# A change to a kernel

A Trainium2 kernel in raw Bass. Each change is traced through the code before it is run; then its result is given, and at the end why.

## The inputs

From the reference program:

~~~python
D_MODEL = 1024
BATCH = 1
SEQ = 256
DEPTH = 2
HEAD_DIM = 64
A_Q_HEADS = 8
A_KV_HEADS = 2
A_BLOCK = 128
WINDOW = 128
ROPE_THETA = 10000.0
B_HEADS = 8
GRID_W = 64
NA_MAX_KH = 8
NA_KW = 16
NA_QBLOCK_W = 16
NA_SPAN_W = 2 * NA_KW
A_Q_DIM = A_Q_HEADS * HEAD_DIM
A_KV_DIM = A_KV_HEADS * HEAD_DIM
B_DIM = B_HEADS * HEAD_DIM
ATTN_IN = A_Q_DIM + 2 * A_KV_DIM + 3 * B_DIM
ATTN_OUT = A_Q_DIM + B_DIM
SSM_D_INNER = 2 * D_MODEL
SSM_HEAD_DIM = 64
SSM_HEADS = SSM_D_INNER // SSM_HEAD_DIM
SSM_GROUPS = 8
SSM_STATE = 128
SSM_CONV = 5
SSM_CHUNK = 128
SSM_CONV_DIM = SSM_D_INNER + 2 * SSM_GROUPS * SSM_STATE
SSM_IN = SSM_D_INNER + SSM_CONV_DIM + 2 * SSM_HEADS
D_FF = 4 * D_MODEL
DN_ALPHA = (2 * DEPTH) ** 0.25
DN_BETA = (8 * DEPTH) ** -0.25
LN_EPS = 1e-5
RMS_EPS = 1e-5
NEG_INF = -1e30
N_ATTN_LAYERS = (DEPTH + 1) // 2
N_SSM_LAYERS = DEPTH // 2
EPS = 1e-6
BLOCK_Q = 128
RET_HEADS = 4
RET_DK = 64
RET_DV = 128
RET_CHUNK = 128
FOX_HEADS = 4
FOX_DH = 128
MLA_HEADS = 4
def setup_inputs(seed=0):
    out = dict(first_inputs(seed))
    for name, value in second_inputs(seed + 1).items():
        if name != "x":
            out[name + "_2"] = value
    return out
def setup_inputs(seed=0):
    import zlib
    import numpy as np
    out = dict(_drawn_inputs(seed))
    spreads = {}
    factors = {'attn_sink': 8.0,
     'attn_rpb': 5.934,
     'ssm_conv_b': 3.34,
     'ssm_D': 3.925,
     'mla_q_norm_g_2': 8.0,
     'mla_kv_norm_g_2': 5.379,
     'gate_b_2': 8.0,
     'router_grp_b_2': 5.941,
     'router_exp_b_2': 8.0}
    for name, (base, spread) in spreads.items():
        noise = np.random.default_rng([zlib.crc32(name.encode()), seed]).standard_normal(out[name].shape)
        drawn = base * np.exp(spread * noise) if base else spread * noise
        out[name] = __import__('jax').numpy.asarray(drawn.astype(out[name].dtype))
    for name, factor in factors.items():
        out[name] = (out[name] * factor).astype(out[name].dtype)
    return out
~~~

## The kernel

This version passes the check below. Parts that the changes do not touch are left out, as marked.

~~~python
from contextlib import ExitStack
import numpy as np
import concourse.bass as bass
from concourse import mybir
F32 = mybir.dt.float32
I32 = mybir.dt.int32
ALU = mybir.AluOpType
ACT = mybir.ActivationFunctionType
AX = mybir.AxisListType.X
P = 128
T = 256
D = 1024
NEG = -1e30
NRING = 4
SLAB = 4096
NE = 32
CAP = 64
ALPHA = float(4 ** 0.25)
# ... lines 19 to 26 left out
    def at(self, *key):
        if self.counting:
            return []
        return self.known[key]
class Counted:
    def then_inc(self, sem, n=1):
        return self
# ... lines 34 to 39 left out
class Engine:
# ... lines 41 to 45 left out
    def wait_ge(self, *events):
        need = {}
        for ev in events:
            for sem, value in ev if isinstance(ev, list) else [ev] if ev else []:
                need[sem] = max(need.get(sem, 0), value)
        for sem, value in need.items():
            if self.past.get(sem, 0) < value:
                self.past[sem] = value
                self.e.wait_ge(self.sems[sem], value)
    def then_inc(self, ins, *keys):
        self.n[self.sem] = self.n.get(self.sem, 0) + 1
        ins.then_inc(self.sems[self.sem], 1)
        ev = (self.sem, self.n[self.sem])
        for key in keys:
            self.board.put(key if isinstance(key, tuple) else (key,), ev)
        return ev
# ... lines 62 to 65 left out
        for key in keys:
            self.board.put(key if isinstance(key, tuple) else (key,), ev)
        return ev
    def mm(self, o, lhsT, rhs, start, stop):
        return self.e.matmul(o, lhsT=lhsT, rhs=rhs, start=start, stop=stop, skip_group_check=True)
# ... lines 71 to 74 left out
    def ts(self, o, i, s1, s2, op0, op1=None):
        if s2 is None:
            return self.e.tensor_scalar(o, i, s1, None, op0)
        return self.e.tensor_scalar(o, i, s1, s2, op0, op1)
    def stt(self, o, i0, s, i1, op0, op1):
        return self.e.scalar_tensor_tensor(out=o, in0=i0, scalar=s, in1=i1, op0=op0, op1=op1)
    def tt(self, o, a, b, op):
        return self.e.tensor_tensor(o, a, b, op)
# ... lines 83 to 90 left out
class Places:
# ... lines 92 to 96 left out
        self.turn = list(range(n))
        self.tenant = [None] * n
    def take(self, key, hold=False):
# ... lines 100 to 102 left out
        was, self.tenant[i], self.home[key] = self.tenant[i], key, i
        return i, was
    def drop(self, key):
        self.turn.append(self.home[key])
# ... lines 107 to 123 left out
def build(nc, d, out, consts):
    with ExitStack() as ctx:
        board = Board()
        at = board.at
        def sb(name, shape, dt=F32):
            return ctx.enter_context(nc.sbuf_tensor(name, shape, dt))
        psb = [ctx.enter_context(nc.psum_tensor(f"ps{i}", [P, 512], F32))[:, :] for i in range(8)]
        banks = Places(psb)
        ringt = sb("ring", [P, NRING * SLAB])
        X = sb("X", [P, 2, D])[:, :, :]
        XTGB = sb("XTGB", [P, SLAB])[:, :]
# ... lines 135 to 144 left out
        ASZ = 29008
# ... lines 146 to 155 left out
        for name in ("x0", "x1", "aq0", "aq1", "aq2", "aq3", "ident", "rope", "consts", "c", "pos", "gb", "sink", "ssmp", "late", "keep", "half0", "half1", "ada_b", "cols", "mod", "gate_b",
                     "fox_fb", "mla_g", "abias", "router_b", "rw", "srow", "se0", "se1", "se2", "out"):
            sems[name] = ctx.enter_context(nc.semaphore("s_" + name))
        for i in range(NRING + 5):
            sems[f"ring{i}"] = ctx.enter_context(nc.semaphore(f"s_ring{i}"))
        for e in ("pe", "act", "dve", "pool"):
            for st in STAGES:
                sems[f"{e}_{st}"] = ctx.enter_context(nc.semaphore(f"s_{e}_{st}"))
        for e in ("pe", "act", "pool"):
            for l in range(2):
                sems[f"{e}_gen{l}"] = ctx.enter_context(nc.semaphore(f"s_{e}_gen{l}"))
        for l in range(2):
            for j in range(3):
                sems[f"gen{l}_w{j}"] = ctx.enter_context(nc.semaphore(f"s_gen{l}_w{j}"))
            sems[f"gen{l}_x"] = ctx.enter_context(nc.semaphore(f"s_gen{l}_x"))
        ring = Places(slots + [None, None, XTGB, arena.ap[:, ASZ - 2 * SLAB:ASZ - SLAB], arena.ap[:, ASZ - SLAB:]])
        ring.begin(NRING)
        shape = {}
        def load(sp, key, src, kc, n, hold=False):
            i, was = ring.take(key, hold)
            if was is not None:
                sp.wait_ge(at("free", was))
            shape[key] = (kc, n)
            sp.landed(sp.e.dma_start(ring.bufs[i][:, 0:kc * n], src), f"ring{i}", ("w", key))
        def slab(sp, key, name, off, kc, n, hold=False):
            load(sp, key, d[name][off:off + P * kc * n].rearrange("(p f) -> p f", p=P), kc, n, hold)
        def slabs_in_halves(sp, keys, name, offs, kc, n):
            place = {}
            for h in range(2):
                for j, (key, off) in enumerate(zip(keys, offs)):
                    if h == 0:
                        place[key], was = ring.take(key)
                        if was is not None:
                            sp.wait_ge(at("free", was))
# ... lines 190 to 194 left out
        def weights(key):
            kc, n = shape[key]
            return ring.of(key)[:, 0:kc * n].rearrange("p (c n) -> p c n", c=kc)
        def bank(pe, *key, hold=False):
            i, was = banks.take(key, hold)
            if was is not None:
                pe.wait_ge(at("read", *was))
            return psb[i]
        def ps_of(*key):
            return banks.of(key)
        def bcast(src):
            return src.partition_broadcast(P)
        def gemm_t1(pe, key, s, n, t, ready=None, kcs=8, xt=XT, mid=None):
            w = weights(s)
            ps = bank(pe, *key, t)
            pe.wait_ge(at("w", s), None if callable(ready) else ready)
            for c in range(kcs):
                if mid and c == kcs - 2:
                    mid()
                if callable(ready) and c % 2 == 0:
                    pe.wait_ge(ready(c))
                ins = pe.mm(ps[:, 0:n], xt[:, c, t * P:(t + 1) * P], w[:, c, 0:n], c == 0, c == kcs - 1)
            pe.then_inc(ins, (*key, t), *([("free", s)] if t else []))
        def gemm_t(pe, key, s, n, by_t=None, kcs=8, xt=XT):
            for t in range(2):
                gemm_t1(pe, key, s, n, t, by_t[t] if by_t else None, kcs, xt)
        def gemm_f(pe, key, s, nf, kcs=8, xt=XT, also=None, mid=None):
            w = weights(s)
            for f in range(0, nf, 2):
                ps = bank(pe, *key, f // 2)
                pe.wait_ge(at("w", s), also)
                for j in range(2):
                    if mid and f == nf - 2 and j == 1:
                        mid()
# ... lines 229 to 231 left out
                pe.then_inc(ins, (*key, f // 2), *([("free", s)] if f == nf - 2 else []))
        def two(ps):
            return ps.rearrange("p (a b) -> p a b", a=2)
        def turn(pe, key, t, src_of, n, *events):
            for c0 in range(0, n, 4):
                ps = bank(pe, *key, t, c0)
                pe.wait_ge(*[ev(c0) if callable(ev) else ev for ev in events])
# ... lines 239 to 250 left out
        def turn_rows(pe, n, t, rows, *events):
            v = rows.rearrange("p t (q c) -> p t q c", c=8)
            turn(pe, ("xt", n), t, lambda c: v[:, t, :, c], 8, *events)
        def rows_turned(e, n, t):
            turned(e, ("xt", n), t, XT, 8, ("XT", n, t))
        def rows_turned_act(act, n, t, g, b, *events):
            act.wait_ge(at("xt", n, t, 0), *events)
            for c in range(4):
                ins = act.act(XT[:, c, t * P:(t + 1) * P], ps_of("xt", n, t, 0)[:, c * P:(c + 1) * P], ACT.Identity,
                              scale=g[:, c:c + 1], bias=b[:, c:c + 1])
# ... lines 261 to 263 left out
        def rows_turned_dve(v, n, t, g, b, *events):
            v.wait_ge(at("xt", n, t, 4), *events)
            for c in range(4, 8):
                ins = v.ts(XT[:, c, t * P:(t + 1) * P], ps_of("xt", n, t, 4)[:, (c - 4) * P:(c - 3) * P], g[:, c:c + 1],
                           b[:, c:c + 1], ALU.mult, ALU.add)
                if c == 5:
                    v.then_inc(ins, ("XT two", n, t, 4))
            v.then_inc(ins, ("XT", n, t), ("XT two", n, t, 6), ("read", "xt", n, t, 4))
# ... lines 272 to 283 stand in the diff
        gcol = small[:, 256:288].rearrange("p (l a c) -> p l a c", l=2, a=2)
        rcol = [small[:, 384 + 16 * l:400 + 16 * l].rearrange("p (a c) -> p a c", a=2) for l in range(2)]
        rgain = small[:, 416:432].rearrange("p (l c) -> p l c", l=2)
# ... lines 287 to 296 stand in the diff
            v.wait_ge(at("rstd", n, t))
            return v.then_inc(v.ts(X[:, t, :], X[:, t, :], lmv[:, t, 0:1], lrs[:, t:t + 1], ALU.subtract, ALU.mult),
                              ("x", n, t))
        def norm_rows(v, n, t, gbk, *events):
            v.wait_ge(at("x", n, t), gbk, *events)
            k = v.then_inc(v.tt(X[:, t, :], X[:, t, :], GB[:, 0, :], ALU.mult))
            v.wait_ge(k)
            return v.then_inc(v.tt(X[:, t, :], X[:, t, :], GB[:, 1, :], ALU.add), ("x gb", n, t))
# ... lines 305 to 332 left out
        def in_sp(sp):
            sp.landed(sp.e.dma_start(X[:, 0, :], d["x"][0:P, :]), "x0", ("x0", 0))
            sp.landed(sp.e.dma_start(C["ident"], d["const_ident"]), "ident", "ident")
            sp.landed(sp.e.dma_start(X[:, 1, :], d["x"][P:T, :]), "x1", ("x0", 1))
# ... lines 337 to 366 left out
        csil = small[:, 52:60]
# ... lines 368 to 402 left out
        def attn_pe(pe):
            pe.stage("attn")
            w = weights("aq")
            for t in range(2):
# ... lines 407 to 411 left out
                pe.then_inc(ins, ("aq", t), *([("free", "aq")] if t else []))
# ... lines 413 to 416 left out
            def proj(j):
# ... lines 418 to 426 left out
                pe.then_inc(ins, ("ab", j), *([("free", s)] if j in (3, 7, 9) else []))
            def out_a(q):
# ... lines 429 to 434 left out
                pe.then_inc(ins, ("ao a", q), *([("free", "ao0")] if q == 3 else []))
            def out_b(q, cs, before_2=None):
                w = weights("ao1")
                pe.wait_ge(at("w", "ao1"))
# ... lines 439 to 445 left out
                if cs[-1] == 3 and n == 1:
                    pe.then_inc(ins, ("ao", t), *([("free", "ao1")] if t else []))
# ... lines 448 to 505 left out
        def attn_act(act):
            act.stage("attn")
            act.wait_ge(at("c"))
            act.then_inc(act.act(csil, small[:, 44:52], ACT.Silu), "csil")
# ... lines 510 to 557 left out
        def attn_dve(v):
# ... lines 559 to 575 left out
            def scores(h):
# ... lines 577 to 585 left out
                k = v.then_inc(v.stt(s, ps_of("as", h), 0.125, bias, ALU.mult, ALU.add), ("read", "as", h))
# ... lines 587 to 589 left out
                if h < 8:
                    k = v.then_inc(v.ts(sm[:, 0:2], sm[:, 0:2], sinkb[:, h:h + 1], None, ALU.max))
                    v.wait_ge(k)
                v.then_inc(v.ts(sm[:, 2:4], sm[:, 0:2], -1.0, None, ALU.mult), ("amax", h))
            def normalise(h):
# ... lines 595 to 601 left out
                for t in range(2):
                    v.then_inc(v.ts(p_[:, t * T:(t + 1) * T], p_[:, t * T:(t + 1) * T], sm[:, 8 + t:9 + t], None,
                                    ALU.mult), ("ap", h))
            for i in range(AP):
                for h in (2 * i, 2 * i + 1):
# ... lines 607 to 633 stand in the diff
                    o = slice(32 * j, 32 * j + 3)
                    v.then_inc(v.tt(modc[l][o, :], ps_of("ada", l)[o, :], ab[o, :], ALU.add), ("modc", l),
# ... lines 636 to 642 stand in the diff
                for j in range(4):
                    ins = pe.mm(ps[32 * j:32 * j + 3, :], C["e12"][:, 11 - r:14 - r], acc[(4 * r + j) % 8], r == 0, r == 2)
                pe.then_inc(ins, ("ada mm", l, r))
                if r == 2:
                    banks.drop(("ada", l))
        def ada_b_pool(pool, l, ab):
            rows = d["ada_b"][12 * l:12 * l + 12, :].rearrange("(r j) n -> j r n", j=4)
# ... lines 650 to 668 stand in the diff
        def mlp_pe(pe, l, n, hT, h0, acc, turn_0, sA, sB):
            for s in range(8):
                if s == 0:
                    for t in range(2):
                        gemm_t1(pe, ("m1", l, s), ("m1", l, s), 512, t, lambda c: at("XT two", n, t, c),
                                mid=None if t else lambda: turn_rows(pe, n, 1, X, at("x", n, 1)))
                else:
                    ada_pe(pe, l, s, acc)
                    gemm_f(pe, ("m1", l, s), ("m1", l, s), 4, mid=(lambda: ada_pe(pe, l, 8, acc)) if s == 7 else None)
# ... lines 678 to 725 stand in the diff
                act.then_inc(act.act(h0[:, t, :], ps_of("m1", l, 0, t), ACT.Relu), ("relu 0", l, t),
                             ("read", "m1", l, 0, t))
            for s in range(1, 8):
                for fp in range(2):
                    act.wait_ge(at("m1", l, s, fp))
                    act.then_inc(act.act(hT[:, 4 * s + 2 * fp:4 * s + 2 * fp + 2, :], two(ps_of("m1", l, s, fp)),
                                         ACT.Relu), ("relu", l, s, fp), ("read", "m1", l, s, fp))
                if s == 1:
                    for t in range(2):
                        act.wait_ge(at("h0", l, t, 0))
                        act.then_inc(act.act(hT[:, 0:4, t * P:(t + 1) * P],
# ... lines 737 to 739 left out
            act.then_inc(act.cp(sU, ps_of("P", l, 1)), ("P1", l), ("read", "P", l, 1))
        def block_sums(v, l, s, hT, sA, sB):
            a11, a12, a21, a22 = blocks_a(hT, s)
            b11, b12, b21, b22 = blocks_b(l, s)
            s1, s2, s3, s4_ = sA[s % 2]
            t1, t2, t3, t4 = sB
# ... lines 746 to 752 left out
            k = v.then_inc(v.tt(s2, s1, a11, ALU.subtract), ("S", l, s))
            v.then_inc(v.tt(s3, a11, a21, ALU.subtract), ("S", l, s))
            v.wait_ge(k)
            v.then_inc(v.tt(s4_, a12, s2, ALU.subtract), ("S", l, s))
            v.wait_ge(at("w", ("m2", l, s)), at("P done", l, s - 1, 5) if s else at("ada mm", l, 2))
            k1 = v.then_inc(v.tt(t1, b12, b11, ALU.subtract), ("T", l, s, 5))
            if s:
                v.wait_ge(at("P done", l, s - 1, 7))
            v.then_inc(v.tt(t3, b22, b12, ALU.subtract), ("T", l, s, 7))
# ... lines 762 to 789 stand in the diff
                    ada_dve(v, l, s, acc, ab)
                    block_sums(v, l, 0, hT, sA, sB)
                for fp in range(2 if s else 0):
                    h = hT[:, 4 * s + 2 * fp:4 * s + 2 * fp + 2, :]
                    v.wait_ge(at("relu", l, s, fp))
                    v.then_inc(v.tt(h, h, h, ALU.mult), ("h", l, s))
                if s < 7:
                    if l and s == 1:
                        gain_dve(v, 0)
                    ada_dve(v, l, s, acc, ab)
            for s in range(1, NS):
                block_sums(v, l, s, hT, sA, sB)
# ... lines 802 to 809 left out
        acc0 = [arena.get(512) for _ in range(8)]
# ... lines 811 to 814 left out
        sU0 = arena.get(512)
# ... lines 816 to 832 left out
        def gain_dve(v, l):
            for j in range(2):
                g = mcol[l][:, 1 + 3 * j, :]
                v.wait_ge(at("mcol", l), at("lncol"))
                v.then_inc(v.stt(g, g, 1.0, gcol[:, l, j, :], ALU.add, ALU.mult), ("gain", l))
# ... lines 838 to 845 left out
        def mlp0_pe(pe):
            pe.stage("mlp0")
            mlp_pe(pe, 0, 1, hT0, h00, acc0, lambda: turn_rows(pe, 2, 0, X, at("x", 2, 0)), sA0, sB0)
        def mlp0_act(act):
            act.stage("mlp0")
            mlp_act(act, 0, hT0, h00, sU0)
            for t in range(2):
                norm_turned_act(act, 2, t)
        def mlp0_dve(v):
            v.stage("mlp0")
# ... lines 856 to 864 stand in the diff
        zT = arena.get(16, T)
        xcT = arena.get(32, T)
        xF = arena.get(2, 2048)
# ... lines 868 to 891 left out
        SP = 16
        def ssm_sp(sp):
            for s in (4, 5, 6, 7, 8, 9, 10, 11, 0, 1, 2, 3):
                slab(sp, ("sw", s), "ssm_w_in", s * P * SLAB, 8, 512)
                if s == 4:
                    slab(sp, "sdt", "ssm_w_dt", 0, 8, 64)
            for s in range(4):
                slab(sp, ("so", s), "ssm_w_out", s * P * SLAB, 4, 1024)
        def ssm_pool(pool):
# ... lines 901 to 916 left out
            for i in range(SP):
                if i >= 3:
                    pool.wait_ge(at("sy", i - 3))
# ... lines 920 to 925 left out
        def z_chunk(pe, f):
# ... lines 927 to 932 left out
            pe.then_inc(ins, ("z", f), *([("free", s)] if f % 4 == 3 else []))
        def so_part(pe, s, q):
# ... lines 935 to 937 left out
            pe.wait_ge(at("w", ("so", s)), at("yn", 2 * s), at("yn", 2 * s + 1))
# ... lines 939 to 941 left out
            if q == 3:
                pe.then_inc(ins, ("free", ("so", s)), *([("so", 1)] if s == 3 else []))
            elif s == 3 and q == 1:
                pe.then_inc(ins, ("so", 0))
        def ssm_pe(pe):
# ... lines 947 to 969 left out
            for t in range(2):
                gemm_t1(pe, ("st",), ("sw", 4), 512, t, lambda c: at("XT two", 2, t, c))
                if t == 0:
                    turn_rows(pe, 2, 1, X, at("x", 2, 1))
# ... lines 974 to 997 left out
            def apply(i):
                E = s_E[i % 3]
                ps = bank(pe, "sy", i)
                pe.wait_ge(at("E", i), at("xFB", i // 4))
                for k, (x, s, l0, l1, e0) in enumerate(((xF, 0, 0, T, 0), (xF, 1, P, T, 640), (xB, 0, 0, P, 512),
                                                        (xB, 1, 0, T, 256))):
                    for o in range(2):
# ... lines 1005 to 1011 stand in the diff
                pe.then_inc(pe.mm(ps[:, 0:T], C["ones"], xcT[:, 2 * g, :], True, True), ("sn", g))
            for f in range(4):
                z_chunk(pe, f)
            for i in range(SP + 5):
                if i % 2 == 0 and i < SP:
                    cb_group(i // 2)
                if 2 <= i < SP + 2:
# ... lines 1019 to 1023 left out
                elif i < 16:
                    so_part(pe, 0, i - 12)
                elif i < 19:
# ... lines 1027 to 1030 left out
            turn_rows(pe, 3, 0, X, at("x", 3, 0))
            so_part(pe, 3, 3)
            for q in range(4):
                banks.drop(("so", q))
        def ssm_act(act):
# ... lines 1036 to 1044 left out
            for n, i in enumerate(CONV):
# ... lines 1046 to 1052 left out
                for q in range(2):
                    act.then_inc(act.act(v_[:, q, :], u[:, q, 0:T], ACT.Identity, scale=prm[:, f0 + q, 0:1],
# ... lines 1055 to 1063 left out
                if n == 8:
                    act.wait_ge(at("arow mm"))
                    act.then_inc(act.cp(arow[0:32, :], ps_of("arow")[0:32, 0:T]), "arow", ("read", "arow"))
                    act.then_inc(act.act(arow[32:64, :], ps_of("arow")[32:64, 0:T], ACT.Copy, scale=-1.0), "arow",
# ... lines 1068 to 1083 left out
            def norm_b(g):
                r = xcT[:, 2 * g, :]
                act.wait_ge(at("sn", g))
                k = act.then_inc(act.act(r, ps_of("sn", g)[:, 0:T], ACT.Ln, scale=1.0 / 256, bias=epst),
                                 ("read", "sn", g))
                act.wait_ge(k)
                act.then_inc(act.act(r, r, ACT.Exp, scale=-0.5), ("yr", g))
# ... lines 1091 to 1104 left out
        def ssm_dve(v):
            v.stage("ssm")
            v.wait_ge(at("XT", 2, 1), at("ssmp"))
            def conv(n, i):
                u, v_ = s_u[n % 2], s_v[n % 2]
                for q in range(2):
                    f = 2 * i + q
                    v.wait_ge(at("conv0", i, q))
                    for c in range(1, 5):
                        k = v.then_inc(v.stt(v_[:, q, :], u[:, q, c:c + T], prm[:, f, c:c + 1], v_[:, q, :], ALU.mult,
# ... lines 1115 to 1128 left out
            k = v.then_inc(v.ts(aa, dtt, -1.0, None, ALU.mult))
            v.wait_ge(k)
            v.then_inc(v.tt(aa, aa, dtt, ALU.min), "dt min")
            for n, i in enumerate(CONV):
                conv(n, i)
                if n == 2:
                    v.wait_ge(at("dt log"))
                    k1 = v.then_inc(v.stt(dtt, dtt, 0.0, aa, ALU.max, ALU.add))
                    v.wait_ge(at("a exp"))
                    k2 = v.then_inc(v.ts(ang, ang, -1.0, None, ALU.mult))
                    v.wait_ge(k1, k2)
                    v.then_inc(v.tt(aa, dtt, ang.unsqueeze(1).to_broadcast([P, 2, 64]), ALU.mult), "a")
                if n == 8:
                    v.wait_ge(at("acol mm"))
                    ps = ps_of("acol")[:, 0:P].rearrange("p (t d h) -> p t d h", t=2, d=2)
                    v.then_inc(v.ts(ncol, ps[:, :, 0, :], -1.0, None, ALU.mult), "cols", ("read", "acol"))
                    k = v.then_inc(v.cp(bcol, ps[:, :, 1, :]), "cols", ("read", "acol"))
                    v.wait_ge(k, at("cols"), at("arow mm"))
                    v.then_inc(v.tt(scol, bcol, ncol, ALU.subtract), "scol")
# ... lines 1148 to 1155 left out
            def least(i):
                E = s_E[i % 3]
                v.wait_ge(at("rows", i), at("scol"))
                for o in range(2):
                    h = 2 * i + o
                    v.then_inc(v.stt(E[:, o, 0:P], E[:, o, T:384], scol[:, 0, h:h + 1], E[:, o, 0:P], ALU.add,
                                     ALU.min), ("least", i))
                    v.then_inc(v.stt(E[:, o, 384:512], E[:, o, P:T], scol[:, 1, h:h + 1], E[:, o, 384:512],
                                     ALU.subtract, ALU.min), ("least", i))
# ... lines 1165 to 1174 left out
            def skip(f):
                v.wait_ge(at("sy", f))
                v.then_inc(v.stt(xcT[:, f, :], xcT[:, f, :], dd[:, f:f + 1], ps_of("sy", f)[:, 0:T], ALU.mult, ALU.add),
                           ("read", "sy", f), ("y", f))
# ... lines 1179 to 1186 left out
            def norm_c(g):
                v.wait_ge(at("yr", g))
                for f in (2 * g, 2 * g + 1):
# ... lines 1190 to 1195 stand in the diff
                        cb_group(i // 2)
                if 1 <= i <= SP:
                    weigh(i - 1)
                if 2 <= i < SP + 2:
                    skip(i - 2)
                if i >= 3 and i % 2 == 1 and (i - 3) // 2 < 8:
# ... lines 1202 to 1207 stand in the diff
                norm_turned(v, 3, t)
            norm_rows_all(v, 3, at("gb", "ln3"))
        arena.pos = 0
# ... lines 1211 to 1218 left out
        hrows = arena.get(2, D)
# ... lines 1220 to 1224 left out
        acc1 = [arena.get(512) for _ in range(8)]
# ... lines 1226 to 1229 left out
        sU1 = arena.get(512)
        assert arena.pos <= ASZ - SLAB
        sA1, sB1 = strassen_places(acc_at, h0_at, ab_at)
        rs2 = small[:, 60:62]
        def square_act(act, n, t, hh, x, *events):
            act.wait_ge(*events)
            act.then_inc(act.act(hh[:, t, :], x[:, t, :], ACT.Square, acc=rs2[:, t:t + 1]), ("sq", n, t))
        def rms_var(v, n, t):
            v.wait_ge(at("sq", n, t))
            v.then_inc(v.ts(rs2[:, t:t + 1], rs2[:, t:t + 1], 1.0 / D, 1e-6, ALU.mult, ALU.add), ("var", n, t))
        def rms_rows(e, n, t, hh, x, c0=0, c1=8):
            e.wait_ge(at("rstd", n, t))
            o = hh[:, t, :].rearrange("p (c q) -> p q c", c=8)[:, :, c0:c1]
            i = x[:, t, :].rearrange("p (q c) -> p q c", c=8)[:, :, c0:c1]
            if e.name == "act":
                ins = e.act(o, i, ACT.Copy, scale=rs2[:, t:t + 1])
            else:
                ins = e.ts(o, i, rs2[:, t:t + 1], None, ALU.mult)
            e.then_inc(ins, *[("hh", n, t, c) for c in range(c0, c1, 4)])
        def turn_chunks(pe, n, t, hh):
            turn(pe, ("xt", n), t, lambda c: hh[:, t, c * P:(c + 1) * P], 8, lambda c0: at("hh", n, t, c0))
# ... lines 1251 to 1274 left out
        def mlp1_pe(pe):
            pe.stage("mlp1")
            mlp_pe(pe, 1, 3, hT1, h01, acc1, lambda: turn_chunks(pe, 5, 0, hrows), sA1, sB1)
        def mlp1_act(act):
# ... lines 1279 to 1281 left out
            act.wait_ge(at("angle"))
            act.then_inc(act.act(sv[:, :, 32:64], rA, ACT.Sin), "sin")
            act.wait_ge(at("angle+"))
            act.then_inc(act.act(cv[:, :, 0:32], rA, ACT.Sin), "cos")
# ... lines 1286 to 1291 stand in the diff
            v.wait_ge(at("XT", 3, 1), at("pos"), at("consts"))
            k = v.then_inc(v.cp(posf, posi))
            v.wait_ge(k)
            for t in range(2):
                k = v.then_inc(v.ts(rA[:, t, :], C["inv"], posf[:, t:t + 1], None, ALU.mult))
            MAGIC = 12582912.0
            v.wait_ge(k)
            k = v.then_inc(v.ts(rB, rA, float(1.0 / (2 * np.pi)), MAGIC, ALU.mult, ALU.add))
            v.wait_ge(k)
            k = v.then_inc(v.ts(rB, rB, MAGIC, None, ALU.subtract))
            for cst in (6.28125, 0.0019350051879882812, 3.019916050995584e-07):
                v.wait_ge(k)
                k = v.then_inc(v.stt(rA, rB, -cst, rA, ALU.mult, ALU.add))
            PI = 3.1415925
            v.wait_ge(k)
            v.then_inc(v.ts(rA, rA, PI, -PI, ALU.min, ALU.max), "angle")
# ... lines 1308 to 1310 left out
            v.then_inc(v.ts(sv[:, :, 0:32], sv[:, :, 32:64], -1.0, None, ALU.mult), "rope2")
            k = v.then_inc(v.ts(rA, rA, float(np.pi / 2), None, ALU.add))
            v.wait_ge(k)
            k = v.then_inc(v.ts(rB, rA, float(np.pi), float(-2 * np.pi), ALU.is_gt, ALU.mult))
            v.wait_ge(k)
            k = v.then_inc(v.tt(rA, rA, rB, ALU.add))
            v.wait_ge(k)
            v.then_inc(v.ts(rA, rA, PI, -PI, ALU.min, ALU.max), "angle+")
            v.wait_ge(at("cos"))
# ... lines 1320 to 1331 stand in the diff
        gT = arena.get(24, T)
        work = arena.pos
        rqk = arena.get(2, 512)
        rqT, rkT = arena.get(2, T), arena.get(2, T)
# ... lines 1336 to 1374 left out
        assert arena.pos <= ASZ - 2 * SLAB
# ... lines 1376 to 1451 left out
        def causal_dve(v, l, br, h, what, bufs):
            sc, pr, pt, st = bufs
            k_ = (br, l)
            if what == "scores":
# ... lines 1456 to 1459 left out
                k = v.then_inc(v.stt(s[:, 0:384], ps_of("cs", *k_, h)[:, 0:384], 1.0, C["cm"], ALU.mult, ALU.add),
# ... lines 1461 to 1465 left out
                v.then_inc(v.ts(sm[:, 2:4], sm[:, 0:2], -1.0, None, ALU.mult), ("cmax", *k_, h))
            elif what == "normalise":
# ... lines 1468 to 1471 left out
                for t, (o0, o1) in enumerate(CB):
                    v.then_inc(v.ts(pr[h % 3][:, o0:o1], pr[h % 3][:, o0:o1], sm[:, 8 + t:9 + t], None, ALU.mult),
# ... lines 1474 to 1478 left out
        def mix_pe(pe, l, nn):
            pe.stage(f"mix{l}")
            def gap(n):
                what, q = fill(l, n)
                if what == "gate":
# ... lines 1484 to 1489 left out
                    pe.then_inc(ins, ("g", l, q), *([("free", s)] if q % 4 == 3 else []))
# ... lines 1491 to 1558 left out
            for t in range(2):
# ... lines 1560 to 1563 left out
                pe.then_inc(ins, ("qp", l, t), *([("free", ("wq", l))] if t else []))
# ... lines 1565 to 1573 left out
            for t in range(2):
# ... lines 1575 to 1577 left out
                pe.then_inc(ins, ("vm", l, t), *([("free", ("wkv", l))] if t else []))
# ... lines 1579 to 1614 left out
            def router(t, n):
# ... lines 1616 to 1619 left out
                if n:
                    pe.then_inc(ins, ("rt", l, t), *([("free", ("router", l))] if t else []))
                    banks.drop(("rt", l, t))
            def out(t, n, **between):
                ps = bank(pe, "ob", l, t, n)
                pe.wait_ge(at("w", ("ow", l, n)))
                for c in range(8):
                    if f"before_{c}" in between:
                        between[f"before_{c}"]()
                    pe.wait_ge(at("mg", l, c // 2))
                    ins = pe.mm(ps, mg[:, c, t * P:(t + 1) * P], ws[n][:, c, :], c == 0, c == 7)
                pe.then_inc(ins, ("ob", l, t, n), *([("free", ("ow", l, n))] if t else []))
# ... lines 1632 to 1643 left out
        def mix_act(act, l, nn):
            act.stage(f"mix{l}")
            def gap(n):
                what, q = fill(l, n)
                if what == "gate":
                    act.wait_ge(at("g", l, q), at("ngb", l))
                    act.then_inc(act.act(gT[:, q, :], ps_of("g", l, q)[:, 0:T], ACT.Exp, bias=gb[:, q:q + 1], scale=-1.0),
# ... lines 1651 to 1662 left out
            for fp in range(2):
                act.wait_ge(at("fq", l, fp))
                act.then_inc(act.act(fqT[:, 2 * fp:2 * fp + 2, :], two(ps_of("fq", l, fp)), ACT.Copy, scale=FS),
# ... lines 1666 to 1676 left out
            for t in range(2):
                act.wait_ge(k)
                k = act.then_inc(act.act(sq_q, misc[:, t, 4:260], ACT.Square, acc=rs_q[:, t:t + 1]), ("mq sq", l))
            k = None
            for t in range(2):
                act.wait_ge(k)
                k = act.then_inc(act.act(sq_k, misc[:, t, 260:388], ACT.Square, acc=rs_k[:, t:t + 1]), ("mkv sq", l))
# ... lines 1684 to 1697 left out
            for h in range(0, 4, 2):
                act.wait_ge(at("qn", l, h))
                act.then_inc(act.act(qnT[:, h:h + 2, :], two(ps_of("qn", l, h)), ACT.Copy, scale=MS), ("mla ready", l),
# ... lines 1701 to 1724 left out
        def mix_dve(v, l, nn):
# ... lines 1726 to 1728 left out
            def gap(n):
                what, q = fill(l, n - 1)
                if what == "gate":
                    v.wait_ge(at("gexp", l, q))
                    k = v.then_inc(v.ts(gT[:, q, :], gT[:, q, :], 1.0, None, ALU.add))
# ... lines 1734 to 1736 left out
            v.then_inc(v.ts(gb, gb, -1.0, None, ALU.mult), ("ngb", l))
# ... lines 1738 to 1758 left out
            for q in range(8):
                k = v.then_inc(v.e.bn_stats(st8[:, q, :], ps_of("ro", l, q // 4)[:, (q % 4) * P:(q % 4 + 1) * P]))
# ... lines 1761 to 1859 left out
            for br in range(3):
                for fp in range(4):
                    m_ = mg[:, 2 * fp:2 * fp + 2, :]
# ... lines 1863 to 2161 left out
        def moe_act(act, l, nn):
# ... lines 2163 to 2165 left out
            def turned_x(i):
                for c0 in (0, 4):
# ... lines 2168 to 2170 left out
                    for c in range(c0, c0 + 4):
                        ins = act.act(xg[:, c, :], ps_of("xg", l, i, c0)[:, (c - c0) * P:(c - c0 + 1) * P], ACT.Identity,
                                      scale=mcol[l][:, 4, c:c + 1], bias=mcol[l][:, 3, c:c + 1])
# ... lines 2174 to 2346 left out
            sp = Engine("sp", eng, sems, board)
# ... lines 2348 to 2550 left out
~~~

## The check

Each version is built for the chip and then run in the instruction-level simulator with its race detector on. The run must end, and the outputs must be finite and agree with the reference within bounds. A version can fail by a data race, a semaphore race, a deadlock, NaN or inf, wrong values, a read of memory that it has not written, or a refusal by the build. The simulator fills memory that was never written with NaN and refuses most reads of bytes that still belong to an earlier tile. The race detector takes semaphore waits and drains, with what follows from them, as order. Queue order serves between TensorE's matmuls and transposes, except in the row-tile case below; on another engine it does not order a compute instruction's write after an earlier compute instruction's read, whatever the distance. It also counts as data races, when nothing orders them, two engines on one PSUM bank and 32-partition quadrant, reads included; two matmuls from different row tiles of one tiling mode into one bank and quadrant; and two Pool instructions in which different Q7 cores both read or both write the same 16 partitions, the cores being counted from each operand's start partition. A wait on an engine's compute instruction covers its earlier compute instructions. Most reads of SBUF or PSUM bytes last written under another tensor's name are refused, padding included.

## Change 1, to the kernel above

~~~diff
--- before.py
+++ after.py
@@ -272,12 +272,11 @@
         lst = small[:, 0:24].rearrange("p (t a b) -> p t a b", t=2, a=2)
         lmv = small[:, 24:28].rearrange("p (t a) -> p t a", t=2)
         lrs = small[:, 28:30]
-        def add_rows(v, key, t, scale=True):
+        def add_rows(v, key, t):
             for h in range(2):
                 x = X[:, t, h * 512:(h + 1) * 512]
                 v.wait_ge(at(*key, t))
-                ps = ps_of(*key, 2 * t + h)
-                k = v.then_inc(v.stt(x, x, ALPHA, ps, ALU.mult, ALU.add) if scale else v.tt(x, x, ps, ALU.add),
+                k = v.then_inc(v.stt(x, x, ALPHA, ps_of(*key, 2 * t + h), ALU.mult, ALU.add),
                                ("read", *key, 2 * t + h))
             return k
         lncol = small[:, 192:256].rearrange("p (n a c) -> p n a c", n=4, a=2)
@@ -287,10 +286,10 @@
         rbias = small[:, 432:504].rearrange("p (l e) -> p l e", l=2)
         mcol = [small[:, 288 + 48 * l:336 + 48 * l].rearrange("p (a c) -> p a c", a=6) for l in range(2)]
         def norm_v(v, n, t, k):
-            v.wait_ge(k)
             for h in range(2):
-                k = v.then_inc(v.e.bn_stats(lst[:, t, h, :], X[:, t, h * 512:(h + 1) * 512]))
-            v.wait_ge(k)
+                v.wait_ge(k(h) if callable(k) else k)
+                e = v.then_inc(v.e.bn_stats(lst[:, t, h, :], X[:, t, h * 512:(h + 1) * 512]))
+            v.wait_ge(e)
             k = v.then_inc(v.e.bn_aggr(lmv[:, t, :], lst[:, t, :, :]))
             v.wait_ge(k)
             v.then_inc(v.ts(lrs[:, t:t + 1], lmv[:, t, 1:2], 1.0, 1e-5, ALU.mult, ALU.add), ("var", n, t))
@@ -607,27 +606,31 @@
                     scores(h)
                 for h in (2 * i, 2 * i + 1):
                     normalise(h)
+            ada_piece(v, 0, 0, acc0)
             for t in range(2):
                 k = add_rows(v, ("ao",), t)
                 norm_v(v, 1, t, k)
                 norm_turned(v, 1, t)
             norm_rows_all(v, 1, at("gb", "ln1"))
-        PIECES = [(0,), (1, 2), (3, 4), (5, 6), (7, 8), (9, 10), (11,), ()]
-        def ada_sp(sp, l, n):
-            for s in PIECES[n]:
-                slab(sp, ("ada", l, s), "ada_w", (l * 12 + s) * P * SLAB, 8, 512)
+        EARLY = (1, 2)
+        PIECES = ([(1,), (2, 3), (4, 5), (6, 7), (8, 9), (10,), (11,), ()],
+                  [(2,), (3, 4), (5, 6), (7, 8), (9,), (10,), (11,), ()])
+        def ada_slab(sp, l, s):
+            slab(sp, ("ada", l, s), "ada_w", (l * 12 + s) * P * SLAB, 8, 512)
+        def ada_piece(v, l, s, acc):
+            w = weights(("ada", l, s))
+            m_ = acc[s % 8]
+            v.wait_ge(at("w", ("ada", l, s)), at("csil"))
+            if s >= 8:
+                v.wait_ge(at("ada mm", l, s // 4 - 2))
+            k = v.then_inc(v.ts(m_, w[:, 0, :], csil[:, 0:1], None, ALU.mult))
+            for c in range(1, 8):
+                v.wait_ge(k)
+                k = v.then_inc(v.stt(m_, w[:, c, :], csil[:, c:c + 1], m_, ALU.mult, ALU.add),
+                               *([("ada", l, s), ("free", ("ada", l, s))] if c == 7 else []))
         def ada_dve(v, l, n, acc, ab):
-            for s in PIECES[n]:
-                w = weights(("ada", l, s))
-                m_ = acc[s % 8]
-                v.wait_ge(at("w", ("ada", l, s)), at("csil"))
-                if s >= 8:
-                    v.wait_ge(at("ada mm", l, s // 4 - 2))
-                k = v.then_inc(v.ts(m_, w[:, 0, :], csil[:, 0:1], None, ALU.mult))
-                for c in range(1, 8):
-                    v.wait_ge(k)
-                    k = v.then_inc(v.stt(m_, w[:, c, :], csil[:, c:c + 1], m_, ALU.mult, ALU.add),
-                                   *([("ada", l, s), ("free", ("ada", l, s))] if c == 7 else []))
+            for s in PIECES[l][n]:
+                ada_piece(v, l, s, acc)
             if n == 7:
                 v.wait_ge(at("ada mm", l, 2), at("ada_b", l))
                 for j in range(4):
@@ -636,7 +639,7 @@
                                ("read", "ada", l))
         def ada_pe(pe, l, n, acc):
             for r in range(3):
-                if n < 2 or 4 * r + 3 not in PIECES[n - 2]:
+                if n < 2 or 4 * r + 3 not in PIECES[l][n - 2]:
                     continue
                 ps = bank(pe, "ada", l, hold=True) if r == 0 else ps_of("ada", l)
                 pe.wait_ge(at("consts"), *[at("ada", l, 4 * r + j) for j in range(4)])
@@ -650,19 +653,30 @@
             for j in range(4):
                 pool.landed(pool.e.dma_start(ab[32 * j:32 * j + 3, :], rows[j]), "ada_b", ("ada_b", l))
         NS = 7
-        ORDER = (1, 2, 3, 5, 7, 6, 4), (1, 2, 3, 5, 6, 7, 4)
-        READ = (1, 2, 3, 5, 6, 7, 4)
+        ORDER = (1, 2, 3, 5, 7, 6, 4), (1, 5, 6, 2, 3, 7, 4)
+        PLAIN = {2: 0, 3: 1, 4: 2}
         def blocks_a(hT, s):
             return [hT[:, 4 * s + 2 * k:4 * s + 2 * k + 2, t * P:(t + 1) * P] for t in range(2) for k in range(2)]
         def blocks_b(l, s):
             w = weights(("m2", l, s))
             return [w[:, 2 * k:2 * k + 2, n * 512:(n + 1) * 512] for k in range(2) for n in range(2)]
         def mlp_sp(sp, l):
-            ring.tenant[NRING + 4] = ("so", 3) if l else "ao1"
-            ring.turn.append(NRING + 4)
+            ring.tenant[NRING + 4] = "scan" if l else "ao1"
+            if l:
+                ring.turn.insert(1, NRING + 4)
+                for s in range(EARLY[l]):
+                    ada_slab(sp, l, s)
+            else:
+                ring.turn.append(NRING + 4)
             for s in range(8):
                 slab(sp, ("m1", l, s), "mlp_w1", (l * 8 + s) * P * SLAB, 8, 512)
-                ada_sp(sp, l, s)
+                if s == 0 and l:
+                    ring.turn[0:4] = ring.turn[2:4] + ring.turn[0:2]
+                elif s == 0:
+                    for i in range(EARLY[l]):
+                        ada_slab(sp, l, i)
+                for i in PIECES[l][s]:
+                    ada_slab(sp, l, i)
             for s in range(8):
                 slab(sp, ("m2", l, s), "mlp_w2", (l * 8 + s) * P * SLAB, 4, 1024)
             ring.turn.remove(NRING + 4)
@@ -678,48 +692,43 @@
                 if s == 1:
                     for t in range(2):
                         turn(pe, ("h0", l), t, lambda c: h0[:, t, c * P:(c + 1) * P], 4, at("relu 0", l, t))
-            def out(q, before_2=None):
+            def plain(ps, q, start, mid=None):
                 w = weights(("m2", l, NS))
-                ps = bank(pe, "mo", l, q, hold=True)
                 pe.wait_ge(at("w", ("m2", l, NS)), at("h", l, NS))
                 t, n_ = q // 2, q % 2
                 for c in range(4):
-                    if c == 2 and before_2:
-                        before_2()
-                    ins = pe.mm(ps, hT[:, 4 * NS + c, t * P:(t + 1) * P], w[:, c, n_ * 512:(n_ + 1) * 512], c == 0, c == 3)
-                if q == 3:
-                    pe.then_inc(ins, ("free", ("m2", l, NS)), ("mo", l, 1))
-                elif q == 1:
-                    pe.then_inc(ins, ("mo", l, 0))
+                    if c == 2 and mid:
+                        mid()
+                    ins = pe.mm(ps, hT[:, 4 * NS + c, t * P:(t + 1) * P], w[:, c, n_ * 512:(n_ + 1) * 512],
+                                start and c == 0, c == 3)
+                return ins
             for s in range(NS):
                 a11, a12, a21, a22 = blocks_a(hT, s)
                 b11, b12, b21, b22 = blocks_b(l, s)
                 s1, s2, s3, s4_ = sA[s % 2]
                 t1, t2, t3, t4 = sB
                 pairs = {1: (a11, b11), 2: (a12, b21), 3: (s4_, b22), 4: (a22, t4), 5: (s1, t1), 6: (s2, t2), 7: (s3, t3)}
+                last = s == NS - 1
                 pe.wait_ge(at("w", ("m2", l, s)), at("h", l, s))
-                for k in ORDER[s == NS - 1]:
+                for k in ORDER[last]:
                     ps = ps_of("P", l, k) if s else bank(pe, "P", l, k, hold=True)
                     a, b = pairs[k]
-                    if k == 3:
+                    if k in (3, 5, 6, 7):
                         pe.wait_ge(at("S", l, s))
                     if k >= 4:
                         pe.wait_ge(at("T", l, s, k))
                     for c in range(2):
-                        ins = pe.mm(ps, a[:, c, :], b[:, c, :], s == 0 and c == 0, s == NS - 1 and c == 1)
+                        ins = pe.mm(ps, a[:, c, :], b[:, c, :], s == 0 and c == 0, last and c == 1 and k not in PLAIN)
                     pe.then_inc(ins, ("P done", l, s, k), *([("free", ("m2", l, s))] if k == 3 else []),
-                                *([("P", l, k)] if s == NS - 1 else []))
-                    if s == NS - 1 and k == 6:
-                        for i in READ:
-                            banks.drop(("P", l, i))
-                        out(0)
-                        out(1)
-            out(2)
+                                *([("P", l, k)] if last and k not in PLAIN else []))
+                    if last and k in PLAIN:
+                        pe.then_inc(plain(ps, PLAIN[k], False), ("P", l, k))
+            ps = bank(pe, "mo", l)
+            for k in ORDER[1]:
+                banks.drop(("P", l, k))
             if l == 0:
                 turn_0()
-            out(3, turn_0 if l else None)
-            for q in range(4):
-                banks.drop(("mo", l, q))
+            pe.then_inc(plain(ps, 3, True, turn_0 if l else None), ("free", ("m2", l, NS)), ("mo", l))
         def mlp_act(act, l, hT, h0, sU):
             for t in range(2):
                 act.wait_ge(at("m1", l, 0, t))
@@ -762,28 +771,34 @@
             v.wait_ge(k1, at("P done", l, s - 1, 6) if s else None)
             k2 = v.then_inc(v.tt(t2, b22, t1, ALU.subtract), ("T", l, s, 6))
             v.wait_ge(k2, at("P done", l, s - 1, 4) if s else None)
-            v.then_inc(v.tt(t4, t2, b21, ALU.subtract), ("T", l, s, 4), ("free", ("m2", l, s)))
-        def blocks_out(v, l, t, sU):
+            v.then_inc(v.tt(t4, b21, t2, ALU.subtract), ("T", l, s, 4), ("free", ("m2", l, s)))
+        def blocks_out(v, l, n, t, sU):
             x = [[X[:, t, n * 512:(n + 1) * 512] for n in range(2)] for t in range(2)]
             def p(k):
                 v.wait_ge(at("P", l, k))
                 return ps_of("P", l, k)
             def step(ins, *read):
-                v.wait_ge(v.then_inc(ins, *[("read", "P", l, k) for k in read]))
+                k = v.then_inc(ins, *[("read", "P", l, k) for k in read])
+                v.wait_ge(k)
+                return k
             if t == 0:
                 v.wait_ge(at("P1", l))
                 step(v.stt(x[0][0], x[0][0], ALPHA, p(1), ALU.mult, ALU.add), 1)
-                step(v.tt(x[0][0], x[0][0], p(2), ALU.add), 2)
-                step(v.stt(x[0][1], x[0][1], ALPHA, p(3), ALU.mult, ALU.add), 3)
-                step(v.tt(x[0][1], x[0][1], p(5), ALU.add))
+                step(v.stt(x[0][1], x[0][1], ALPHA, p(5), ALU.mult, ALU.add))
                 step(v.stt(x[1][1], x[1][1], ALPHA, p(5), ALU.mult, ALU.add), 5)
                 step(v.tt(sU, sU, p(6), ALU.add), 6)
                 step(v.tt(x[0][1], x[0][1], sU, ALU.add))
-                return
-            step(v.tt(sU, sU, p(7), ALU.add), 7)
-            step(v.stt(x[1][0], x[1][0], ALPHA, p(4), ALU.mult, ALU.subtract), 4)
-            step(v.tt(x[1][0], x[1][0], sU, ALU.add))
-            step(v.tt(x[1][1], x[1][1], sU, ALU.add))
+                norm_v(v, n, 0, lambda h: step(v.tt(x[0][h], x[0][h], p(2 + h), ALU.add), 2 + h))
+            else:
+                step(v.tt(sU, sU, p(7), ALU.add), 7)
+                step(v.stt(x[1][0], x[1][0], ALPHA, sU, ALU.mult, ALU.add))
+                step(v.tt(x[1][1], x[1][1], sU, ALU.add))
+                def rest(h):
+                    if h == 0:
+                        return step(v.tt(x[1][0], x[1][0], p(4), ALU.add), 4)
+                    v.wait_ge(at("mo", l))
+                    return v.then_inc(v.tt(x[1][1], x[1][1], ps_of("mo", l), ALU.add), ("read", "mo", l))
+                norm_v(v, n, 1, rest)
         def mlp_dve(v, l, hT, acc, ab, sA, sB):
             for s in range(8):
                 if s == 7:
@@ -856,9 +871,7 @@
             v.wait_ge(at("XT", 1, 1))
             mlp_dve(v, 0, hT0, acc0, ab0, sA0, sB0)
             for t in range(2):
-                blocks_out(v, 0, t, sU0)
-                k = add_rows(v, ("mo", 0), t, False)
-                norm_v(v, 2, t, k)
+                blocks_out(v, 0, 2, t, sU0)
                 norm_turned(v, 2, t)
             norm_rows_all(v, 2, at("gb", "ln2"))
         arena.pos = 0
@@ -1005,7 +1018,7 @@
                         h = 2 * i + o
                         ins = pe.mm(ps[64 * o:64 * o + 64, l0:l1], x[:, s, h * 64:h * 64 + 64],
                                     E[:, o, e0:e0 + l1 - l0], k == 0, k == 3)
-                pe.then_inc(ins, ("sy", i))
+                pe.then_inc(ins, ("sy", i), *([("free", "scan")] if i == SP - 1 else []))
             def norm_b(g):
                 ps = bank(pe, "sn", g)
                 pe.wait_ge(at("ysq", g), at("consts"))
@@ -1190,6 +1203,8 @@
                     v.then_inc(v.stt(zT[:, f, :], zT[:, f, :], dd[:, 16 + f:17 + f], xcT[:, 2 * g, :], ALU.mult,
                                      ALU.mult), ("yn", g))
             for i in range(SP + 5):
+                if i == SP + 2:
+                    ada_piece(v, 1, 0, acc1)
                 if i < SP:
                     least(i)
                     if i % 2 == 0:
@@ -1202,6 +1217,7 @@
                     norm_a((i - 3) // 2)
                 if i >= 5 and i % 2 == 1 and (i - 5) // 2 < 8:
                     norm_c((i - 5) // 2)
+            ada_piece(v, 1, 1, acc1)
             for t in range(2):
                 k = add_rows(v, ("so",), t)
                 norm_v(v, 3, t, k)
@@ -1286,6 +1302,7 @@
             mlp_act(act, 1, hT1, h01, sU1)
             for t in range(2):
                 square_act(act, 5, t, hrows, X, at("x gb", 4, t))
+                rms_rows(act, 5, t, hrows, X, 4, 8)
                 rms_turned_act(act, 0, 5, t)
         def mlp1_dve(v):
             v.stage("mlp1")
@@ -1320,12 +1337,10 @@
             v.then_inc(v.cp(cv[:, :, 32:64], cv[:, :, 0:32]), "rope2")
             mlp_dve(v, 1, hT1, acc1, ab1, sA1, sB1)
             for t in range(2):
-                blocks_out(v, 1, t, sU1)
-                k = add_rows(v, ("mo", 1), t, False)
-                norm_v(v, 4, t, k)
+                blocks_out(v, 1, 4, t, sU1)
                 norm_rows(v, 4, t, at("gb", "ln4"))
                 rms_var(v, 5, t)
-                rms_rows(v, 5, t, hrows, X)
+                rms_rows(v, 5, t, hrows, X, 0, 4)
                 rms_turned(v, 0, 5, t)
         arena.pos = xbase
         yT = [arena.get(4, T) for _ in range(3)]
~~~

### Trace

**Step 1. The diff, hunk by hunk.**
- `add_rows` loses `scale`; only the ALPHA form remains.
- `norm_v` takes an event or a callable `k(h)`, and waits per half.
- `attn_dve` gains `ada_piece(v, 0, 0, acc0)`. `PIECES` becomes per-layer, with `EARLY = (1, 2)`.
- `ada_pe` uses `PIECES[l]`.
- `ORDER[1]`, `PLAIN` and `mlp_sp` change: slot 8, its tenant "scan", early slabs and a rotation of `ring.turn`.
- `mlp_pe`: output pieces 0 to 2 accumulate into the banks of P2, P3 and P4. Piece 3 gets a bank ("mo", l), taken without hold before the P banks are dropped.
- `t4` changes sign, and `blocks_out` absorbs the add of mo and the norm.
- `ssm_pe` posts ("free", "scan"); `ssm_dve` gains two ada pieces.
- `rms_rows` for layer 1 is split between act (4 to 8) and DVE (0 to 4).

**Step 2. `add_rows`, `norm_v`.** The remaining printed callers use ("ao",) and ("so",), which had the default scale. In `norm_v` an ordinary event is waited on twice, and the second wait is skipped by `past`. `v.wait_ge(e)` follows the second `bn_stats`, and a wait on an engine's compute instruction covers its earlier compute instructions, so both halves are ready for `bn_aggr`.

**Step 3. Ada pieces, layer 0.** The load order is m1 0, ada 0, ada 1, m1 1, ada 2, ada 3, and so on. `PIECES[0]` together with piece 0 covers 0 to 11. `ada_pe` fires where 3, 7 and 11 occur: indices 1, 3 and 6, so n = 3, 5 and 8. All three are called (s = 3, s = 5, and the mid of s = 7). Piece 8 rewrites acc[0] and waits on ("ada mm", 0, 0). Whether acc0[0] overlaps attention scratch that PE may still read depends on arena lines left out.

**Step 4. Ada pieces, layer 1.** `PIECES[1]` plus pieces 0 and 1 covers 0 to 11. The numbers 3, 7 and 11 again lie at indices 1, 3 and 6. Piece 8 comes at s = 3 and waits for the multiply issued by PE at s = 3, whose weights load before ada 7 and 8; no cycle arises there.

**Step 5. Ring in layer 1.** Let turn be [a, b, c, d], holding so0 to so3. The insert gives [a, 8, b, c, d]. Ada 0 goes to a and ada 1 to 8, leaving [b, c, d, a, 8]. m1 0 goes to b, leaving [c, d, a, 8, b]. The swap gives [a, 8, c, d, b]. Ada 2 waits for ada 0's release, which DVE gives at i = 18. m1 1 waits for ada 1's release after the loop. Neither release waits for mlp1. ("free", "scan") is posted at ("sy", 15) and matches `at("free", was)`. What else of the SSM lies in slot 8's bytes is left out.

**Step 6. Strassen arithmetic.** With t4 = b21 − t2, P4 is added instead of subtracted. x[0][0] gets P1 and P2. x[0][1] gets P5, P1+P6 and P3. x[1][0] gets P1+P6+P7 and P4. x[1][1] gets P5, the same sum and mo. `PLAIN` puts q 0, 1 and 2, that is (t, n) = (0,0), (0,1) and (1,0), into P2, P3 and P4. `start and c == 0` is false there, so those matmuls add to written columns. The values agree.

**Step 7. Banks at the end of `mlp_pe`.** There are eight: `psb` has `range(8)`. At s = 0 seven are taken with `bank(pe, "P", l, k, hold=True)`. The ada bank is dropped at r = 2, in the mid of m1 slab 7, before that. So `banks.turn` holds one bank, x.

What does a take without hold do to the turn? Lines 100 to 102 are left out, but printed uses fix it. `drop` does `self.turn.append(self.home[key])` and is called only for held keys. `mlp_sp` ends with `ring.turn.remove(NRING + 4)` after loads without hold have used that slot, so such a take leaves its place in the turn, at the back.

Now run `ps = bank(pe, "mo", l)`. It takes x, tenant ("mo", 0), and the turn is [x] again. The loop `for k in ORDER[1]: banks.drop(("P", l, k))` appends seven, giving [x, P1, P5, P6, P2, P3, P7, P4]. The front is mo's own bank.

**Step 8. The next take in layer 0.** `if l == 0: turn_0()` runs `turn_rows(pe, 2, 0, X, ...)`, whose `turn` begins with `ps = bank(pe, *key, t, c0)`. This takes x, with `was` = ("mo", 0), so `pe.wait_ge(at("read", *was))` waits for ("read", "mo", 0). Could that event already have been met? Its only source is `rest(1)` in `blocks_out` at t = 1: `v.wait_ge(at("mo", l))`, then the add with `("read", "mo", l)`. The event ("mo", 0) is posted by `pe.then_inc(plain(ps, 3, True, ...), ..., ("mo", l))`, which PE issues after `turn_0()`.

So PE waits for DVE's read of mo, and DVE waits for PE's mo, which stands behind PE's wait in the same queue. DVE in fact stops sooner: `norm_turned(v, 2, 0)`, before `blocks_out` at t = 1, needs the transposes that PE has not issued.

**Step 9. Does the earlier form share this?** It took mo banks with `hold=True` and dropped them after `turn_0`, so x was out of the turn while the transposes took P3 and P5. That protection went with the hold. In layer 1 the mid at c = 2 of `plain` would meet the same wait before ("mo", 1) is posted.

**Step 10. Remaining places.** In `mlp1_act`, `rms_rows` overwrites the Square output in hrows, but only after ("rstd", 5, t), which follows ("var") and therefore ("sq"). Keys ("hh", 5, t, 4) and ("hh", 5, t, 0) are each posted once. The producer of rstd is left out; were it inside `rms_turned_act`, that would be another hang. The piece at i = 18 follows `skip(15)`, hence all `apply` matmuls. The arena overlaps of acc0 and acc1 stay open.

**Step 11. Weighing.** Possible arena overlaps in steps 3 to 5 rest on unseen layouts. The bank cycle of steps 7 and 8 holds on every schedule and is met in mlp0. The forecast is that PE and DVE stop for ever at the end of the first MLP; the remaining doubt is the unseen body of `take`.

Verdict before the run: it deadlocks (chance of passing: 7 in 100).

### Result

The version deadlocked.

~~~text
DeadlockException: Deadlock detected!
simulate(): machine quiescent with 58 timeline(s) still parked — deadlock:
  core 0 I-13289: parked on SemWait { wait: SyncWait { sync_type: semaphore, id: 143, ant_name: Some("s_pe_mlp0"), wait_mode: sem_ge_imm, wait_value: Some(76), wait_reg: None }, receive_overhead_ns: 8 }
  core 0 I-136: parked on SemWait { wait: SyncWait { sync_type: semaphore, id: 143, ant_name: Some("s_pe_mlp0"), wait_mode: sem_ge_imm, wait_value: Some(78), wait_reg: None }, receive_overhead_ns: 0 }
  core 0 I-16017: parked on SemWait { wait: SyncWait { sync_type: semaphore, id: 143, ant_name: Some("s_pe_mlp0"), wait_mode: sem_ge_imm, wait_value: Some(77), wait_reg: None }, receive_overhead_ns: 7 }
[cut]
~~~

## Trying a fix

Steps 7 and 8 found it. Counting `mlp0` increments, 75 precede `turn_0`; its transposes would likely be 76 and 77, and `("mo", 0)`, also `("free", ("m2", 0, 7))`, is 78. The three printed waits need exactly these; PE's own wait is likely in the cut part.

~~~diff
--- before.py
+++ after.py
@@ -724,5 +724,5 @@
                     if last and k in PLAIN:
                         pe.then_inc(plain(ps, PLAIN[k], False), ("P", l, k))
-            ps = bank(pe, "mo", l)
+            ps = bank(pe, "mo", l, hold=True)
             for k in ORDER[1]:
                 banks.drop(("P", l, k))
@@ -730,4 +730,5 @@
                 turn_0()
             pe.then_inc(plain(ps, 3, True, turn_0 if l else None), ("free", ("m2", l, NS)), ("mo", l))
+            banks.drop(("mo", l))
         def mlp_act(act, l, hT, h0, sU):
             for t in range(2):
~~~

Held, mo's bank leaves the turn, so `turn_0` takes the banks of P1 and P5 in both layers. DVE reads both before `norm_v` of rows 0 and without mo, so the cycle is gone. The drop brings the count back to eight. What remains open lies beyond the old stop: arena overlaps of `acc1` and slot 8, and the unseen producer of rstd for 5, which is likely not act, since norm 4 needs one before `square_act`. Chance of passing: 80 in 100.

The patched version passed the check.

The pass confirms that the hold cures the cycle in both layers; the patched version was not run on a chip. The patch adds no wait of its own and gives up no part of the change: `turn_0` still stands before the last product ends, and the plain products still share the banks of P2 to P4. The count of 75 takes one increment per transpose group, which rests on the left-out end of `turn`. The take of mo is printed once and serves both layers, so no other place needs mending.

## Why change 1 failed

A bank taken without `hold` keeps its place in the turn, and its next taker waits until the last tenant has been read. That take must therefore not come, on the same engine, ahead of the product that fills the bank. The rule comes from `take`, as its printed uses show it, and from `bank`; before the change the hold on the mo banks kept them out of the turn.

A chip would hang too (not run): the Trainium skill's page on debugging hangs names unsatisfiable semaphore waits as a cause.

The trace in hindsight. The forecast before the run was right. Steps 7 and 8 decided it and hold; step 8 also saw that DVE stops earlier, at the transposes. Step 7 rested on the left-out body of `take`, inferred from `drop` and `ring.turn.remove(NRING + 4)`; the deadlock and the pass of the patched version bear it out. The layer 1 hang that step 9 adds was never reached, since the failing run stopped in layer 0, and the repair removes it as well. The open doubts of steps 3, 5 and 10, on arena overlap, slot 8 and the producer of rstd, rested on left-out lines; the patched version keeps those lines, and they trip nothing in the simulator.

To carry over. When a change takes a rotating PSUM bank without a hold, run the rotation by hand up to the next takes on that engine. If the same bank comes round before the instruction that fills it has been issued, the engine waits for a reader that waits for it.
